# A change to a kernel

A Trainium2 kernel in Tile for eight cores. Each change is traced through the code before it is run; then its result is given, and at the end why.

## The inputs

From the reference program:

~~~python
D_MODEL = 1024
BATCH = 1
SEQ = 256
DEPTH = 2
N_MIXERS = 2
EPS = 1e-6
A_HEADS = 16
A_KV_HEADS = 4
A_HEAD_DIM = D_MODEL // A_HEADS
A_GROUP = A_HEADS // A_KV_HEADS
A_QKV_DIM = (A_HEADS + 2 * A_KV_HEADS) * A_HEAD_DIM
WINDOW = 128
ROPE_THETA = 10000.0
B_HEADS = 8
B_HEAD_DIM = D_MODEL // B_HEADS
B_KEY_DIM = B_HEADS * B_HEAD_DIM
B_IN_DIM = 4 * B_KEY_DIM + 2 * B_HEADS
CONV_WIDTH = 4
CHUNK = 64
D_FF = 3584
N_EXPERTS = 8
TOP_K = 2
kernel_name = "hybrid_swa_sink_gdn_moe"
_drawn_inputs = setup_float32
def setup_float32(seed: int = 0) -> dict:
    key = jax.random.key(0)
    ks = iter(jax.random.split(key, 32))
    n_a = (DEPTH + 1) // 2
    n_b = DEPTH // 2
    def normal(shape, scale):
        return jax.random.normal(next(ks), shape, jnp.float32) * scale
    def gain(shape):
        return 1.0 + 0.02 * jax.random.normal(next(ks), shape, jnp.float32)
    x = jax.random.normal(next(ks), (BATCH, SEQ, D_MODEL), jnp.float32)
    dt = jnp.exp(jax.random.uniform(next(ks), (n_b, B_HEADS), jnp.float32, math.log(1e-3), math.log(1e-1)))
    dt_bias = dt + jnp.log(-jnp.expm1(-dt))
    a_log = jnp.log(jax.random.uniform(next(ks), (n_b, B_HEADS), jnp.float32, 1.0, 16.0))
    return {
        'x': x,
        'a_norm': gain((n_a, D_MODEL)),
        'a_w_qkv': normal((n_a, D_MODEL, A_QKV_DIM), D_MODEL ** -0.5),
        'a_b_qkv': normal((n_a, A_QKV_DIM), 0.02),
        'a_sinks': normal((n_a, A_HEADS), 1.0),
        'a_w_o': normal((n_a, A_HEADS * A_HEAD_DIM, D_MODEL), (A_HEADS * A_HEAD_DIM) ** -0.5),
        'f_norm': gain((n_a, D_MODEL)),
        'f_w_gate': normal((n_a, D_MODEL, D_FF), D_MODEL ** -0.5),
        'f_w_up': normal((n_a, D_MODEL, D_FF), D_MODEL ** -0.5),
        'f_w_down': normal((n_a, D_FF, D_MODEL), D_FF ** -0.5),
        'b_norm': gain((n_b, D_MODEL)),
        'b_w_in': normal((n_b, D_MODEL, B_IN_DIM), D_MODEL ** -0.5),
        'b_conv_w': normal((n_b, CONV_WIDTH, 3 * B_KEY_DIM), CONV_WIDTH ** -0.5),
        'b_a_log': a_log,
        'b_dt_bias': dt_bias,
        'b_o_norm': gain((n_b, B_HEAD_DIM)),
        'b_w_o': normal((n_b, B_KEY_DIM, D_MODEL), B_KEY_DIM ** -0.5),
        'm_norm': gain((n_b, D_MODEL)),
        'm_w_router': normal((n_b, D_MODEL, N_EXPERTS), D_MODEL ** -0.5),
        'm_w_gate': normal((n_b, N_EXPERTS, D_MODEL, D_FF), D_MODEL ** -0.5),
        'm_w_up': normal((n_b, N_EXPERTS, D_MODEL, D_FF), D_MODEL ** -0.5),
        'm_w_down': normal((n_b, N_EXPERTS, D_FF, D_MODEL), D_FF ** -0.5),
        'final_norm': gain((D_MODEL,)),
    }
def setup_float32(seed=0):
    import zlib
    import numpy as np
    out = dict(_drawn_inputs(seed))
    spreads = {}
    factors = {}
    for name, (base, spread) in spreads.items():
        noise = np.random.default_rng([zlib.crc32(name.encode()), seed]).standard_normal(out[name].shape)
        drawn = base * np.exp(spread * noise) if base else spread * noise
        out[name] = __import__('jax').numpy.asarray(drawn.astype(out[name].dtype))
    for name, factor in factors.items():
        out[name] = (out[name] * factor).astype(out[name].dtype)
    return out
def setup_inputs():
    return {k: jnp.asarray(v).astype(jnp.bfloat16) for k, v in setup_float32(0).items()}
~~~

## The kernel

This version passes the check below.

~~~python
import math
import numpy as np
import concourse.bass as bass
from concourse import mybir
from concourse.kernels.custom_comms.mesh import tile_mesh_allgather_device, tile_mesh_alltoall_device
G = [list(range(8))]
ALL = ("core_a", "core_b", "hbm")
BF = mybir.dt.bfloat16
F32 = mybir.dt.float32
H = mybir.dt.float16
ALU = mybir.AluOpType
AF = mybir.ActivationFunctionType
AX = mybir.AxisListType
EPS = 1e-6
NEG = -1e30
def input_shard_spec():
    return {
        "a_w_o": (None, None, ALL),
        "a_sinks": (None, ALL),
        "f_norm": (None, ALL),
        "f_w_gate": (None, None, ALL),
        "f_w_up": (None, None, ALL),
        "f_w_down": (None, ALL, None),
        "b_norm": (None, ALL),
        "b_a_log": (None, ALL),
        "b_dt_bias": (None, ALL),
        "b_w_o": (None, None, ALL),
        "m_w_router": (None, ALL, None),
        "m_w_gate": (None, ALL, None, None),
        "m_w_up": (None, ALL, None, None),
        "m_w_down": (None, ALL, None, None),
    }
def _consts():
    p = np.arange(128)
    ident = np.eye(128, dtype=np.float32)
    tri = (p[:, None] <= p[None, :]).astype(np.float32)
    stri = (p[:, None] < p[None, :]).astype(np.float32)
    def blk(n):
        return (p[:, None] // n == p[None, :] // n).astype(np.float32)
    upper = stri
    lower = stri.T
    u16 = -upper * blk(16)
    l16 = -lower * blk(16)
    offs = []
    for n in (32, 64, 128):
        m = blk(n) - blk(n // 2)
        offs += [upper * m, lower * m]
    mprev = np.where(p[None, :] > p[:, None], 0.0, NEG).astype(np.float32)
    mcur = np.where(p[None, :] <= p[:, None], 0.0, NEG).astype(np.float32)
    ones = np.ones((128, 128), np.float32)
    cb = np.stack([ident, stri, ones, mprev, mcur], 1)
    cf = np.stack([ident, tri, tri, upper, lower, u16, l16] + offs, 1)
    inv = 1.0 / (10000.0 ** (np.arange(0, 64, 2, dtype=np.float32) / 64))
    ang = np.arange(256, dtype=np.float32)[:, None] * inv[None, :]
    c, s = np.cos(ang), np.sin(ang)
    C = np.concatenate([c, c], 1).reshape(2, 128, 1, 64).repeat(3, 2).transpose(1, 0, 2, 3)
    S = np.concatenate([-s, s], 1).reshape(2, 128, 1, 64).repeat(3, 2).transpose(1, 0, 2, 3)
    rope = np.stack([C, S], 1).reshape(128, 2, 384).astype(np.float32)
    eye8 = np.eye(8, dtype=np.float32)[:, None, :].repeat(128, 1)
    return cb, cf, rope, eye8
class Arena:
    def __init__(self, pool):
        self.pool, self.placed, self.n, self.held = pool, [], 0, {}
    def reserve(self, key, nbytes, life):
        self.held[key] = self._place(nbytes, life)
    def __call__(self, shape, dt, name, life):
        size = int(np.prod(shape[1:])) * (4 if dt == F32 else 2)
        self.n += 1
        off = self.held.pop(name) if name in self.held else self._place(size, life)
        return self.pool.tile(list(shape), dt, name=f"{name}_{self.n}", offset=off)
    def _place(self, size, life):
        size = (size + 31) // 32 * 32
        a, b = life
        busy = sorted((o, o + z) for o, z, c, d in self.placed if not (d < a or c > b))
        off = 0
        for lo, hi in busy:
            if off + size <= lo:
                break
            off = max(off, hi)
        self.placed.append((off, size, a, b))
        return off
    @property
    def extent(self):
        return max(o + z for o, z, _, _ in self.placed)
def kernel(tc, ins, outs):
    nc = tc.nc
    out = outs[0]
    cb_np, cf_np, rope_np, eye_np = _consts()
    import ml_dtypes
    cb_d = nc.inline_tensor(cb_np.astype(ml_dtypes.bfloat16), name="cb_d")
    cf_d = nc.inline_tensor(cf_np, name="cf_d")
    rope_d = nc.inline_tensor(rope_np, name="rope_d")
    eye_d = nc.inline_tensor(eye_np, name="eye_d")
    pid = nc.partition_id()
    from contextlib import ExitStack
    with ExitStack() as st:
        A = Arena(st.enter_context(tc.sbuf_pool(name="arena", bufs=1)))
        ps = st.enter_context(tc.psum_pool(name="ps", bufs=1))
        def pmm():
            return ps.tile([128, 2, 256], F32, name="mm", tag="mm", bufs=4)
        def ptr(shape, dt):
            return ps.tile(shape, dt, name="tr", tag="tr", bufs=2)
        def psm(shape):
            return ps.tile(shape, F32, name="sm", tag="sm", bufs=2)
        MM = nc.tensor.matmul
        for nm in ("mg", "mu"):
            A.reserve(nm, 57344, (0, 9))
        for c in range(7):
            A.reserve(f"md{c}", 8192, (8, 10))
        A.reserve("he", 14336, (9, 10))
        x_sb = A([128, 2, 1024], BF, "x_sb", (0, 1))
        xv = ins["x"][0, :, :].rearrange("(t p) d -> p t d", p=128)
        nc.sync.dma_start(out=x_sb[:, 0, :], in_=xv[:, 0, :])
        nc.scalar.dma_start(out=x_sb[:, 1, :], in_=xv[:, 1, :])
        cb = A([128, 5, 128], BF, "cb", (0, 11))
        nc.sync.dma_start(out=cb[:], in_=cb_d[:, :, :])
        rows = A([32, 128], BF, "rows", (0, 1))
        nc.scalar.dma_start(out=rows[0:8, :], in_=ins["a_norm"][0, :].rearrange("(k p) -> k p", p=128))
        wq = A([128, 8, 256], BF, "wq", (0, 1))
        wv_ = ins["a_w_qkv"][0, :, :].rearrange("(k p) c -> p k c", p=128)
        nc.sync.dma_start(out=wq[:, :, 0:128], in_=wv_[:, :, bass.ds(pid * 128, 128)])
        kvoff = (pid // 2) * 64
        nc.sync.dma_start(out=wq[:, :, 128:192], in_=wv_[:, :, bass.ds(kvoff + 1024, 64)])
        nc.sync.dma_start(out=wq[:, :, 192:256], in_=wv_[:, :, bass.ds(kvoff + 1280, 64)])
        biasb = A([128, 256], BF, "biasb", (0, 1))
        bq = ins["a_b_qkv"]
        nc.scalar.dma_start(out=biasb[:, 0:128], in_=bq[0:1, bass.ds(pid * 128, 128)].broadcast_to([128, 128]))
        nc.scalar.dma_start(out=biasb[:, 128:192], in_=bq[0:1, bass.ds(kvoff + 1024, 64)].broadcast_to([128, 64]))
        nc.scalar.dma_start(out=biasb[:, 192:256], in_=bq[0:1, bass.ds(kvoff + 1280, 64)].broadcast_to([128, 64]))
        rope = A([128, 2, 384], F32, "rope", (0, 1))
        nc.sync.dma_start(out=rope[:], in_=rope_d[:, :, :])
        sinkb = A([128, 2], BF, "sinkb", (0, 1))
        nc.scalar.dma_start(out=sinkb[:], in_=ins["a_sinks"][0:1, :].broadcast_to([128, 2]))
        xo = A([128, 2, 128], BF, "xo", (0, 2))
        nc.scalar.dma_start(out=xo[:], in_=xv[:, :, bass.ds(pid * 128, 128)])
        wo = A([128, 8, 128], BF, "wo", (0, 2))
        nc.sync.dma_start(out=wo[:], in_=ins["a_w_o"][0, :, :].rearrange("(k p) c -> p k c", p=128))
        nc.scalar.dma_start(out=rows[8:16, :], in_=ins["m_norm"][0, :].rearrange("(k p) -> k p", p=128))
        nc.scalar.dma_start(out=rows[16:17, :], in_=ins["f_norm"][0:1, :])
        nc.scalar.dma_start(out=rows[17:18, :], in_=ins["b_norm"][0:1, :])
        nc.scalar.dma_start(out=rows[18:19, :], in_=ins["b_o_norm"][0:1, :])
        nc.scalar.dma_start(out=rows[19:20, :], in_=ins["m_norm"][0:1, bass.ds(pid * 128, 128)])
        for j in range(3):
            nc.scalar.dma_start(out=rows[20 + 4 * j:24 + 4 * j, :],
                                in_=ins["b_conv_w"][0, :, bass.ds(pid * 128 + j * 1024, 128)])
        cf = A([128, 13, 128], F32, "cf", (0, 6))
        nc.sync.dma_start(out=cf[:], in_=cf_d[:, :, :])
        oneh = A([128, 8], F32, "oneh", (0, 8))
        nc.scalar.dma_start(out=oneh[:], in_=eye_d[bass.ds(pid, 1), :, :].rearrange("a p e -> (a p) e"))
        alog = A([128, 2], BF, "alog", (0, 6))
        nc.scalar.dma_start(out=alog[:, 0:1], in_=ins["b_a_log"][0:1, :].broadcast_to([128, 1]))
        nc.scalar.dma_start(out=alog[:, 1:2], in_=ins["b_dt_bias"][0:1, :].broadcast_to([128, 1]))
        fnb = A([128, 128], BF, "fnb", (0, 11))
        nc.scalar.dma_start(out=fnb[:], in_=ins["final_norm"][bass.ds(pid * 128, 128)].unsqueeze(0).broadcast_to([128, 128]))
        wr = A([128, 8], BF, "wr", (0, 7))
        nc.scalar.dma_start(out=wr[:], in_=ins["m_w_router"][0, :, :])
        ch = A([128, 128], H, "ch", (0, 11))
        nc.vector.tensor_copy(ch[:], cb[:, 0, :])
        identh = ch[:]
        identb, strib, onesb = cb[:, 0, :], cb[:, 1, :], cb[:, 2, :]
        identf, trif, causf, upf, lof = (cf[:, i, :] for i in range(5))
        wg = A([128, 8, 448], BF, "wg", (0, 3))
        nc.sync.dma_start(out=wg[:], in_=ins["f_w_gate"][0, :, :].rearrange("(k p) c -> p k c", p=128))
        wu = A([128, 8, 448], BF, "wu", (0, 3))
        nc.sync.dma_start(out=wu[:], in_=ins["f_w_up"][0, :, :].rearrange("(k p) c -> p k c", p=128))
        wd = A([112, 4, 1024], BF, "wd", (0, 3))
        nc.sync.dma_start(out=wd[:], in_=ins["f_w_down"][0, :, :].rearrange("(j p) c -> p j c", p=112))
        win = A([128, 8, 4, 128], BF, "win", (0, 5))
        wiv = ins["b_w_in"][0, :, :].rearrange("(k p) c -> p k c", p=128)
        for j in range(4):
            nc.sync.dma_start(out=win[:, :, j, :], in_=wiv[:, :, bass.ds(pid * 128 + j * 1024, 128)])
        wba = A([128, 8, 16], BF, "wba", (0, 5))
        nc.sync.dma_start(out=wba[:], in_=wiv[:, :, 4096:4112])
        wob = A([128, 8, 128], BF, "wob", (0, 7))
        nc.sync.dma_start(out=wob[:], in_=ins["b_w_o"][0, :, :].rearrange("(k p) c -> p k c", p=128))
        eps = A([128, 1], F32, "eps", (0, 11))
        nc.vector.memset(eps[:], EPS)
        lnq = A([128, 1], F32, "lnq", (0, 11))
        nc.vector.memset(lnq[:], math.log(128 ** -0.5))
        iot = A([128, 256], F32, "iot", (0, 8))
        nc.gpsimd.iota(iot[:], pattern=[[1, 256]], base=0, channel_multiplier=0, allow_small_or_imprecise_dtypes=True)
        onef = A([128, 1], F32, "onef", (0, 11))
        nc.vector.memset(onef[:], 1.0)
        mg = A([128, 8, 3584], BF, "mg", (0, 9))
        mu = A([128, 8, 3584], BF, "mu", (0, 9))
        mgv = ins["m_w_gate"][0, 0, :, :].rearrange("(k p) c -> p k c", p=128)
        muv = ins["m_w_up"][0, 0, :, :].rearrange("(k p) c -> p k c", p=128)
        mdv = ins["m_w_down"][0, 0, :, :].rearrange("(j p) c -> p j c", p=128)
        for c in range(7):
            sl = slice(c * 512, (c + 1) * 512)
            nc.sync.dma_start(out=mg[:, :, sl], in_=mgv[:, :, sl])
            nc.sync.dma_start(out=mu[:, :, sl], in_=muv[:, :, sl])
        rp = ptr([128, 32], BF)
        nc.tensor.transpose(rp[:], rows[:], identb[0:32, 0:32])
        cols = A([128, 32], F32, "cols", (0, 11))
        nc.vector.tensor_copy(cols[:], rp[:])
        def rstd_of(ss, n, name, ph, shape=(128, 2)):
            lt = A(list(shape), F32, name + "l", ph)
            nc.scalar.activation(lt[:], ss, AF.Ln, bias=eps[:], scale=1.0 / n)
            rt = A(list(shape), F32, name + "r", ph)
            nc.scalar.activation(rt[:], lt[:], AF.Exp, scale=-0.5)
            return rt
        ssx = A([128, 2], F32, "ssx", (1, 1))
        junk = A([128, 1024], BF, "junk", (0, 11))
        for t in range(2):
            nc.scalar.activation(junk[:], x_sb[:, t, :], AF.Square, accum_out=ssx[:, t:t + 1])
        rx = rstd_of(ssx[:], 1024, "rx", (1, 1))
        xT = A([128, 8, 256], H, "xT", (1, 1))
        for k in range(8):
            tp = ptr([128, 256], BF)
            for t in range(2):
                nc.tensor.transpose(tp[:, t * 128:(t + 1) * 128], x_sb[:, t, k * 128:(k + 1) * 128], identb)
            nc.vector.tensor_scalar(xT[:, k, :], tp[:], cols[:, k:k + 1], None, ALU.mult)
        qp = pmm()
        qkv = A([128, 2, 256], F32, "qkv", (1, 1))
        for t in range(2):
            for k in range(8):
                MM(qp[:, t, :], xT[:, k, t * 128:(t + 1) * 128], wq[:, k, :], start=(k == 0), stop=(k == 7))
            nc.vector.scalar_tensor_tensor(qkv[:, t, :], qp[:, t, :], rx[:, t:t + 1], biasb[:], ALU.mult, ALU.add)
        q6 = qkv[:, :, 0:192].rearrange("p t (h f) -> p t h f", f=64)
        r1 = A([128, 2, 192], F32, "r1", (1, 1))
        r2 = A([128, 2, 192], F32, "r2", (1, 1))
        C = rope[:, 0, :].rearrange("p (t c) -> p t c", t=2)
        S = rope[:, 1, :].rearrange("p (t c) -> p t c", t=2)
        nc.vector.tensor_tensor(r1[:], qkv[:, :, 0:192], C, ALU.mult)
        for t in range(2):
            src = qkv[:, t, 0:192].rearrange("p (h f) -> p h f", f=64)
            dst = r2[:, t, :].rearrange("p (h f) -> p h f", f=64)
            sv = S[:, t, :].rearrange("p (h f) -> p h f", f=64)
            nc.gpsimd.tensor_tensor(dst[:, :, 0:32], src[:, :, 32:64], sv[:, :, 0:32], ALU.mult)
            nc.gpsimd.tensor_tensor(dst[:, :, 32:64], src[:, :, 0:32], sv[:, :, 32:64], ALU.mult)
        qk = A([128, 2, 192], H, "qk", (1, 1))
        nc.vector.tensor_tensor(qk[:], r1[:], r2[:], ALU.add)
        v_sb = A([128, 2, 64], H, "v_sb", (1, 1))
        nc.scalar.copy(v_sb[:], qkv[:, :, 192:256])
        qT = A([128, 256], H, "qT", (1, 1))
        kT = A([128, 256], H, "kT", (1, 1))
        tq = ptr([128, 2, 256], H)
        for t in range(2):
            ts = slice(t * 128, (t + 1) * 128)
            nc.tensor.transpose(tq[:, 0, ts], qk[:, t, 0:128], identh)
            nc.tensor.transpose(tq[0:64, 1, ts], qk[:, t, 128:192], identh)
            nc.tensor.transpose(tq[64:128, 1, ts], qk[:, t, 128:192], identh)
        nc.vector.tensor_copy(qT[:], tq[:, 0, :])
        nc.scalar.copy(kT[:], tq[:, 1, :])
        nsink = A([128, 2], F32, "nsink", (1, 1))
        nc.vector.tensor_scalar(nsink[:], sinkb[:], -1.0, None, ALU.mult)
        op_ = pmm()
        for b in range(2):
            nk = 128 * (b + 1)
            qs = slice(b * 128, (b + 1) * 128)
            sp = [pmm(), pmm()]
            mx = A([128, 2], F32, "mx", (1, 1))
            den = A([128, 4], F32, "den", (1, 1))
            for h in range(2):
                hs = slice(h * 64, (h + 1) * 64)
                MM(sp[h][:, 0, 0:nk], qT[hs, qs], kT[hs, 0:nk], start=True, stop=False)
                if b == 1:
                    MM(sp[h][:, 0, 0:256], identb, cb[:, 3:5, :].rearrange("p a b -> p (a b)"), start=False, stop=True)
                else:
                    MM(sp[h][:, 0, 0:128], identb, cb[:, 4, :], start=False, stop=True)
                nc.vector.tensor_reduce(mx[:, h:h + 1], sp[h][:, 0, 0:nk], AX.X, ALU.max)
                nc.vector.tensor_scalar(mx[:, h:h + 1], mx[:, h:h + 1], -0.125, nsink[:, h:h + 1], ALU.mult, ALU.min)
                pr = A([128, 256], H, "pr", (1, 1))
                nc.scalar.activation(pr[:, 0:nk], sp[h][:, 0, 0:nk], AF.Exp, bias=mx[:, h:h + 1], scale=0.125, accum_out=den[:, h:h + 1])
                nc.scalar.activation(den[:, 2 + h:3 + h], sinkb[:, h:h + 1], AF.Exp, bias=mx[:, h:h + 1], scale=1.0)
                nc.vector.tensor_tensor(den[:, h:h + 1], den[:, h:h + 1], den[:, 2 + h:3 + h], ALU.add)
                nc.vector.reciprocal(den[:, h:h + 1], den[:, h:h + 1])
                nc.vector.tensor_scalar(pr[:, 0:nk], pr[:, 0:nk], den[:, h:h + 1], None, ALU.mult)
                tp = ptr([128, 256], H)
                pT = A([128, 256], H, "pT", (1, 1))
                for c in range(b + 1):
                    nc.tensor.transpose(tp[:, c * 128:(c + 1) * 128], pr[:, c * 128:(c + 1) * 128], identh)
                nc.vector.tensor_copy(pT[:, 0:nk], tp[:, 0:nk])
                for c in range(b + 1):
                    MM(op_[hs, 0, qs], v_sb[:, c, :], pT[:, c * 128:(c + 1) * 128], start=(c == 0), stop=(c == b))
        oT = A([128, 256], H, "oT", (1, 2))
        nc.vector.tensor_copy(oT[:], op_[:, 0, :])
        oall = A([128, 8, 256], H, "oall", (1, 2))
        tile_mesh_allgather_device(tc, oall[:], oT[:], "R P F -> S P R F", replica_groups=G)
        hp = pmm()
        for k in range(8):
            MM(hp[:, 0, :], wo[:, k, :], oall[:, k, :], start=(k == 0), stop=False)
        for t in range(2):
            MM(hp[:, 0, t * 128:(t + 1) * 128], xo[:, t, :], identb, start=False, stop=(t == 1))
        def emit_h(src, name, ncol, ph):
            msgf = A([128, 130], F32, name + "msg", ph)
            msg = msgf[:].bitcast(H)
            nc.scalar.activation(msg[:, 0:256], src, AF.Copy, scale=cols[:, ncol:ncol + 1])
            sq = A([128, 256], F32, name + "sq", ph)
            nc.vector.tensor_tensor(sq[:], src, src, ALU.mult)
            sp = psm([128, 2])
            for t in range(2):
                MM(sp[:, t:t + 1], sq[:, t * 128:(t + 1) * 128], onef[:], start=True, stop=True)
            nc.vector.tensor_copy(msgf[:, 128:130], sp[:])
            gaf = A([128, 8, 130], F32, name + "ga", ph)
            ga = gaf[:].bitcast(H)
            tile_mesh_allgather_device(tc, gaf[:], msgf[:], "R P F -> S P R F", replica_groups=G)
            ssum = A([128, 2], F32, name + "ss", ph)
            nc.vector.tensor_reduce(ssum[:], gaf[:, :, 128:130].rearrange("p s t -> p t s"), AX.X, ALU.add)
            rc = rstd_of(ssum[:], 1024, name, ph)
            bp = psm([128, 256])
            for t in range(2):
                MM(bp[:, t * 128:(t + 1) * 128], rc[:, t:t + 1].broadcast_to([128, 128]), identf, start=True, stop=True)
            rb = A([128, 256], F32, name + "rb", ph)
            nc.vector.tensor_copy(rb[:], bp[:])
            return ga, rc, rb
        h1 = A([128, 256], F32, "h1", (2, 4))
        nc.vector.tensor_copy(h1[:], hp[:, 0, :])
        ga, rc, rb = emit_h(h1[:], "e1", 16, (2, 3))
        hid = A([112, 4, 256], H, "hid", (3, 3))
        for j in range(4):
            gp = pmm()
            js = slice(j * 112, (j + 1) * 112)
            for w_, i in ((wg, 0), (wu, 1)):
                for k in range(8):
                    MM(gp[0:112, i, :], w_[:, k, js], ga[:, k, 0:256], start=(k == 0), stop=(k == 7))
            t1 = A([112, 2, 256], F32, "t1", (3, 3))
            nc.vector.tensor_tensor(t1[:], gp[0:112, :, :], rb[0:112, :].unsqueeze(1).broadcast_to([112, 2, 256]), ALU.mult)
            sg = A([112, 256], F32, "sg", (3, 3))
            nc.scalar.activation(sg[:], t1[:, 0, :], AF.Silu)
            nc.vector.tensor_tensor(hid[:, j, :], sg[:], t1[:, 1, :], ALU.mult)
        snd = A([128, 8, 256], H, "snd", (3, 4))
        for s2 in range(4):
            dp = pmm()
            for i in range(2):
                s = s2 * 2 + i
                for j in range(4):
                    MM(dp[:, i, :], wd[:, j, s * 128:(s + 1) * 128], hid[:, j, :], start=(j == 0), stop=(j == 3))
            if s2 % 2:
                nc.scalar.copy(snd[:, 2 * s2:2 * s2 + 2, :], dp[:])
            else:
                nc.vector.tensor_copy(snd[:, 2 * s2:2 * s2 + 2, :], dp[:])
        rec = A([128, 8, 256], H, "rec", (3, 4))
        tile_mesh_alltoall_device(tc, rec[:], snd[:], "R P S F -> S P R F", replica_groups=G)
        rp2 = pmm()
        for s in range(8):
            MM(rp2[:, 0, :], identh, rec[:, s, :], start=(s == 0), stop=(s == 7))
        h2 = A([128, 256], F32, "h2", (4, 7))
        nc.vector.tensor_tensor(h2[:], rp2[:, 0, :], h1[:], ALU.add)
        ga, rc, rb = emit_h(h2[:], "e2", 17, (4, 6))
        h2t = A([128, 2, 128], F32, "h2t", (4, 7))
        tp2 = ptr([128, 2, 128], F32)
        for t in range(2):
            nc.tensor.transpose(tp2[:, t, :], h2[:, t * 128:(t + 1) * 128], identf)
        nc.vector.tensor_copy(h2t[:], tp2[:])
        cv = A([128, 3, 260], F32, "cv", (5, 6))
        nc.vector.memset(cv[:, :, 0:4], 0.0)
        z = A([128, 256], F32, "z", (5, 6))
        pab = psm([128, 2, 16])
        for t in range(2):
            for k in range(8):
                MM(pab[:, t, :], ga[:, k, t * 128:(t + 1) * 128], wba[:, k, :], start=(k == 0), stop=(k == 7))
        for j in (1, 0, 2, 3):
            pp = pmm()
            for k in range(8):
                MM(pp[:, 0, :], win[:, k, j, :], ga[:, k, 0:256], start=(k == 0), stop=(k == 7))
            dst = cv[:, j, 4:260] if j < 3 else z[:]
            nc.vector.tensor_tensor(dst, pp[:, 0, :], rb[:], ALU.mult)
        bsel = A([128, 2, 16], F32, "bsel", (5, 6))
        gb = A([128, 2, 2], F32, "gb", (5, 6))
        nc.vector.tensor_tensor(bsel[:].rearrange("p t (c e) -> p (t c) e", e=8), pab[:].rearrange("p t (c e) -> p (t c) e", e=8),
                                oneh[:].unsqueeze(1).broadcast_to([128, 4, 8]), ALU.mult)
        nc.vector.tensor_reduce(gb[:].rearrange("p t c -> p (t c)"), bsel[:].rearrange("p t (c e) -> p (t c) e", e=8), AX.X, ALU.add)
        nc.vector.tensor_tensor(gb[:], gb[:], rc[:].unsqueeze(2).broadcast_to([128, 2, 2]), ALU.mult)
        bet = A([128, 2], F32, "bet", (5, 6))
        nc.scalar.activation(bet[:], gb[:, :, 0], AF.Exp, scale=-1.0)
        nc.vector.tensor_scalar(bet[:], bet[:], 1.0, None, ALU.add)
        nc.vector.reciprocal(bet[:], bet[:])
        af = A([128, 2], F32, "af", (5, 6))
        nc.vector.tensor_copy(af[:], alog[:])
        ea = A([128, 1], F32, "ea", (5, 6))
        nc.scalar.activation(ea[:], af[:, 0:1], AF.Exp)
        xa = A([128, 2], F32, "xa", (5, 6))
        nc.vector.tensor_scalar(xa[:], gb[:, :, 1], af[:, 1:2], None, ALU.add)
        xb = A([128, 2], F32, "xb", (5, 6))
        nc.vector.tensor_scalar(xb[:], xa[:], -1.0, None, ALU.mult)
        nc.vector.tensor_tensor(xb[:], xb[:], xa[:], ALU.min)
        nc.scalar.activation(xb[:], xb[:], AF.Exp)
        nc.scalar.activation(xb[:], xb[:], AF.Ln, bias=1.0)
        nc.vector.scalar_tensor_tensor(xa[:], xa[:], 0.0, xb[:], ALU.max, ALU.add)
        gcol = A([128, 2], F32, "gcol", (5, 6))
        nc.vector.tensor_scalar(gcol[:], xa[:], ea[:], -1.0, ALU.mult, ALU.mult)
        pgc = psm([128, 4])
        MM(pgc[:, 0:2], trif, gcol[:], start=True, stop=True)
        MM(pgc[:, 2:4], onef[:].broadcast_to([128, 128]), gcol[:], start=True, stop=True)
        gc = A([128, 4], F32, "gc", (5, 6))
        nc.vector.tensor_copy(gc[:], pgc[:])
        pgb = pmm()
        for t in range(2):
            ts = slice(t * 128, (t + 1) * 128)
            MM(pgb[:, 0, ts], gcol[:, t:t + 1].broadcast_to([128, 128]), trif, start=True, stop=True)
            MM(pgb[:, 1, ts], bet[:, t:t + 1].broadcast_to([128, 128]), identf, start=True, stop=True)
        gbb = A([128, 2, 256], F32, "gbb", (5, 6))
        nc.vector.tensor_copy(gbb[:], pgb[:])
        egb = A([128, 256], F32, "egb", (5, 6))
        nc.scalar.activation(egb[:], gbb[:, 0, :], AF.Exp)
        ecol = A([128, 4], F32, "ecol", (5, 6))
        nc.scalar.activation(ecol[:, 0:2], gc[:, 0:2], AF.Exp)
        nc.vector.tensor_tensor(ecol[:, 0:2], ecol[:, 0:2], bet[:], ALU.mult)
        nc.vector.tensor_tensor(ecol[:, 2:4], gc[:, 2:4], gc[:, 0:2], ALU.subtract)
        nc.scalar.activation(ecol[:, 2:4], ecol[:, 2:4], AF.Exp)
        ck = A([128, 3, 256], F32, "ck", (5, 6))
        for j in (1, 0, 2):
            wcol = 20 + 4 * j
            nc.vector.tensor_scalar(ck[:, j, :], cv[:, j, 1:257], cols[:, wcol:wcol + 1], None, ALU.mult)
            for w_ in range(1, 4):
                nc.vector.scalar_tensor_tensor(ck[:, j, :], cv[:, j, 1 + w_:257 + w_], cols[:, wcol + w_:wcol + w_ + 1], ck[:, j, :], ALU.mult, ALU.add)
            sgm = A([128, 256], F32, "sgm", (5, 6))
            nc.scalar.activation(sgm[:], ck[:, j, :], AF.Exp, scale=-1.0)
            nc.vector.tensor_scalar(sgm[:], sgm[:], 1.0, None, ALU.add)
            nc.vector.reciprocal(sgm[:], sgm[:])
            nc.vector.tensor_tensor(ck[:, j, :], ck[:, j, :], sgm[:], ALU.mult)
        sqk = A([128, 2, 256], BF, "sqk", (5, 6))
        nc.vector.tensor_tensor(sqk[:], ck[:, 0:2, :], ck[:, 0:2, :], ALU.mult)
        pn = pmm()
        MM(pn[:].rearrange("p a b -> p (a b)"), onesb, sqk[:].rearrange("p a b -> p (a b)"), start=True, stop=True)
        rn = A([128, 2, 256], F32, "rn", (5, 6))
        nc.scalar.activation(rn[:], pn[:], AF.Ln, bias=eps[:])
        nc.scalar.activation(rn[:, 0, :], rn[:, 0, :], AF.Exp, scale=-0.5, bias=lnq[:])
        nc.scalar.activation(rn[:, 1, :], rn[:, 1, :], AF.Exp, scale=-0.5)
        qkn = A([128, 2, 256], H, "qkn", (5, 6))
        nc.vector.tensor_tensor(qkn[:], ck[:, 0:2, :], rn[:], ALU.mult)
        qe = A([128, 256], H, "qe", (5, 6))
        nc.vector.tensor_tensor(qe[:], qkn[:, 0, :], egb[:], ALU.mult)
        vb = A([128, 256], H, "vb", (5, 6))
        nc.scalar.copy(vb[:], ck[:, 2, :])
        def mask_exp(name, src_row, col, maskt):
            d = A([128, 128], F32, name, (5, 6))
            nc.vector.tensor_scalar(d[:], src_row, col, 0.0, ALU.subtract, ALU.min)
            nc.scalar.activation(d[:], d[:], AF.Exp)
            return d
        Ys, At = [], []
        vtok, ktok = [], []
        for c in range(2):
            cs = slice(c * 128, (c + 1) * 128)
            tv = ptr([128, 2, 128], H)
            nc.tensor.transpose(tv[:, 0, :], vb[:, cs], identh)
            vt = A([128, 128], F32, f"vt{c}", (5, 6))
            nc.vector.tensor_scalar(vt[:], tv[:, 0, :], bet[:, c:c + 1], None, ALU.mult)
            vtok.append(vt)
            if c == 0:
                nc.tensor.transpose(tv[:, 1, :], qkn[:, 1, cs], identh)
                kt = A([128, 128], H, "kt0", (5, 6))
                nc.vector.tensor_scalar(kt[:], tv[:, 1, :], ecol[:, 2:3], None, ALU.mult)
                ktok.append(kt)
            gp = pmm()
            MM(gp[:, 0, 0:128], qkn[:, 1, cs], qkn[:, 1, cs], start=True, stop=True)
            MM(gp[:, 0, 128:256], qkn[:, 1, cs], qkn[:, 0, cs], start=True, stop=True)
            du = mask_exp(f"du{c}", gbb[:, 0, cs], gc[:, c:c + 1], None)
            dl = A([128, 128], F32, f"dl{c}", (5, 6))
            nc.vector.tensor_scalar(dl[:], gbb[:, 0, cs], gc[:, c:c + 1], 0.0, ALU.subtract, ALU.max)
            nc.scalar.activation(dl[:], dl[:], AF.Exp, scale=-1.0)
            at = A([128, 128], H, f"at{c}", (5, 6))
            tmp = A([128, 128], F32, f"tmp{c}", (5, 6))
            nc.vector.tensor_tensor(tmp[:], du[:], causf, ALU.mult)
            nc.vector.tensor_tensor(at[:], tmp[:], gp[:, 0, 128:256], ALU.mult)
            At.append(at)
            U = A([128, 128], F32, f"U{c}", (5, 6))
            nc.vector.tensor_tensor(tmp[:], du[:], gbb[:, 1, cs], ALU.mult)
            nc.vector.tensor_tensor(U[:], tmp[:], gp[:, 0, 0:128], ALU.mult)
            L = A([128, 128], F32, f"L{c}", (5, 6))
            nc.vector.scalar_tensor_tensor(L[:], gp[:, 0, 0:128], bet[:, c:c + 1], dl[:], ALU.mult, ALU.mult)
            def b16(name, src, mi):
                t_ = A([128, 128], H, f"{name}{c}", (5, 6))
                nc.vector.tensor_tensor(t_[:], src, cf[:, mi, :], ALU.mult)
                return t_
            Pu, Pl = b16("Pu", U[:], 5), b16("Pl", L[:], 6)
            offU = [b16(f"oU{i}", U[:], 7 + 2 * i) for i in range(3)]
            offL = [b16(f"oL{i}", L[:], 8 + 2 * i) for i in range(3)]
            Xl = A([128, 128], H, f"X{c}_0", (5, 6))
            Yu = A([128, 128], H, f"Y{c}_0", (5, 6))
            nc.vector.tensor_tensor(Xl[:], Pl[:], identf, ALU.add)
            nc.vector.tensor_tensor(Yu[:], Pu[:], identf, ALU.add)
            for lvl in range(3):
                p2 = pmm()
                MM(p2[:, 0, 0:128], Pl[:], Pu[:], start=True, stop=True)
                MM(p2[:, 0, 128:256], Pu[:], Pl[:], start=True, stop=True)
                Pu = A([128, 128], H, f"Pu{c}_{lvl}", (5, 6))
                Pl = A([128, 128], H, f"Pl{c}_{lvl}", (5, 6))
                nc.vector.tensor_copy(Pu[:], p2[:, 0, 0:128])
                nc.vector.tensor_copy(Pl[:], p2[:, 0, 128:256])
                x2 = pmm()
                MM(x2[:, 0, 0:128], Pu[:], Xl[:], start=True, stop=True)
                MM(x2[:, 0, 128:256], Pl[:], Yu[:], start=True, stop=True)
                Xn = A([128, 128], H, f"X{c}_{lvl + 1}", (5, 6))
                Yn = A([128, 128], H, f"Y{c}_{lvl + 1}", (5, 6))
                nc.vector.tensor_tensor(Xn[:], x2[:, 0, 0:128], Xl[:], ALU.add)
                nc.vector.tensor_tensor(Yn[:], x2[:, 0, 128:256], Yu[:], ALU.add)
                Xl, Yu = Xn, Yn
            for lvl in range(3):
                zp = pmm()
                MM(zp[:, 0, 0:128], offU[lvl][:], Xl[:], start=True, stop=True)
                Z = A([128, 128], H, f"Z{c}_{lvl}", (5, 6))
                nc.vector.tensor_copy(Z[:], zp[:, 0, 0:128])
                x2 = pmm()
                MM(x2[:, 0, 128:256], Z[:], Yu[:], start=True, stop=True)
                Yn = A([128, 128], H, f"Ym{c}_{lvl}", (5, 6))
                if lvl < 2:
                    MM(x2[:, 0, 0:128], Yu[:], Z[:], start=True, stop=True)
                    Xn = A([128, 128], H, f"Xm{c}_{lvl}", (5, 6))
                    nc.vector.tensor_tensor(Xn[:], Xl[:], x2[:, 0, 0:128], ALU.subtract)
                    Xl = Xn
                nc.vector.tensor_tensor(Yn[:], Yu[:], x2[:, 0, 128:256], ALU.subtract)
                Yu = Yn
            Ys.append(Yu)
        oTp = pmm()
        R0 = A([128, 128], H, "R0", (5, 6))
        nc.vector.tensor_copy(R0[:], vtok[0][:])
        up = pmm()
        MM(up[:, 0, 0:128], Ys[0][:], R0[:], start=True, stop=True)
        u0 = A([128, 128], H, "u0", (5, 6))
        nc.vector.tensor_copy(u0[:], up[:, 0, 0:128])
        MM(oTp[:, 0, 0:128], u0[:], At[0][:], start=True, stop=True)
        MM(up[:, 0, 128:256], ktok[0][:], u0[:], start=True, stop=True)
        S1 = A([128, 128], H, "S1", (5, 6))
        nc.vector.tensor_copy(S1[:], up[:, 0, 128:256])
        up2 = pmm()
        MM(up2[:, 0, 0:128], qkn[:, 1, 128:256], S1[:], start=True, stop=True)
        R1 = A([128, 128], H, "R1", (5, 6))
        tmpR = A([128, 128], F32, "tmpR", (5, 6))
        nc.vector.tensor_scalar(tmpR[:], up2[:, 0, 0:128], ecol[:, 1:2], None, ALU.mult)
        nc.vector.tensor_tensor(R1[:], vtok[1][:], tmpR[:], ALU.subtract)
        MM(up2[:, 0, 128:256], Ys[1][:], R1[:], start=True, stop=True)
        u1 = A([128, 128], H, "u1", (5, 6))
        nc.vector.tensor_copy(u1[:], up2[:, 0, 128:256])
        MM(oTp[:, 0, 128:256], S1[:], qe[:, 128:256], start=True, stop=False)
        MM(oTp[:, 0, 128:256], u1[:], At[1][:], start=False, stop=True)
        og = A([128, 256], F32, "og", (5, 6))
        nc.vector.tensor_copy(og[:], oTp[:, 0, :])
        osq = A([128, 256], BF, "osq", (5, 6))
        nc.vector.tensor_tensor(osq[:], og[:], og[:], ALU.mult)
        pn2 = pmm()
        MM(pn2[:, 0, :], onesb, osq[:], start=True, stop=True)
        ro = A([128, 256], F32, "ro", (5, 6))
        nc.scalar.activation(ro[:], pn2[:, 0, :], AF.Ln, bias=eps[:], scale=1.0 / 128)
        nc.scalar.activation(ro[:], ro[:], AF.Exp, scale=-0.5)
        zs = A([128, 256], F32, "zs", (5, 6))
        nc.scalar.activation(zs[:], z[:], AF.Exp, scale=-1.0)
        nc.vector.tensor_scalar(zs[:], zs[:], 1.0, None, ALU.add)
        nc.vector.reciprocal(zs[:], zs[:])
        nc.vector.scalar_tensor_tensor(zs[:], zs[:], cols[:, 18:19], z[:], ALU.mult, ALU.mult)
        nc.vector.tensor_tensor(ro[:], ro[:], zs[:], ALU.mult)
        ob = A([128, 256], H, "ob", (6, 7))
        nc.vector.tensor_tensor(ob[:], og[:], ro[:], ALU.mult)
        oball = A([128, 8, 256], H, "oball", (6, 7))
        tile_mesh_allgather_device(tc, oball[:], ob[:], "R P F -> S P R F", replica_groups=G)
        h3p = pmm()
        for k in range(8):
            MM(h3p[:, 0, :], wob[:, k, :], oball[:, k, :], start=(k == 0), stop=(k == 7))
        h3T = A([128, 256], F32, "h3T", (7, 7))
        nc.vector.tensor_tensor(h3T[:], h3p[:, 0, :], h2[:], ALU.add)
        h3tp = pmm()
        for t in range(2):
            for k in range(8):
                MM(h3tp[:, 0, t * 128:(t + 1) * 128], oball[:, k, t * 128:(t + 1) * 128], wob[:, k, :], start=(k == 0), stop=(k == 7))
        h3 = A([128, 256], F32, "h3", (7, 11))
        nc.vector.tensor_tensor(h3[:], h3tp[:, 0, :], h2t[:].rearrange("p t d -> p (t d)"), ALU.add)
        msg3 = A([128, 146], F32, "msg3", (7, 8))
        nc.scalar.copy(msg3[:, 0:128].bitcast(H), h3[:])
        wrf = A([128, 8], F32, "wrf", (0, 7))
        nc.vector.tensor_scalar(wrf[:], wr[:], cols[:, 19:20], None, ALU.mult)
        sq3 = A([128, 256], F32, "sq3", (7, 7))
        nc.vector.tensor_tensor(sq3[:], h3T[:], h3T[:], ALU.mult)
        lp = psm([128, 2, 9])
        for t in range(2):
            ts = slice(t * 128, (t + 1) * 128)
            MM(lp[:, t, 0:8], h3T[:, ts], wrf[:], start=True, stop=True)
            MM(lp[:, t, 8:9], sq3[:, ts], onef[:], start=True, stop=True)
        nc.vector.tensor_copy(msg3[:, 128:146], lp[:].rearrange("p t c -> p (t c)"))
        hxf = A([128, 8, 146], F32, "hx", (7, 8))
        hx = hxf[:].bitcast(H)
        tile_mesh_allgather_device(tc, hxf[:], msg3[:], "R P F -> S P R F", replica_groups=G)
        md = []
        for c in range(7):
            md.append(A([128, 4, 1024], BF, f"md{c}", (8, 10)))
            nc.sync.dma_start(out=md[c][:], in_=mdv[:, c * 4:(c + 1) * 4, :])
        lg = A([128, 2, 9], F32, "lg", (8, 8))
        nc.vector.tensor_reduce(lg[:].rearrange("p t c -> p (t c)"), hxf[:, :, 128:146].rearrange("p s c -> p c s"), AX.X, ALU.add)
        r3 = rstd_of(lg[:, :, 8], 1024, "r3", (8, 8))
        lgs = A([128, 2, 8], F32, "lgs", (8, 8))
        nc.vector.tensor_tensor(lgs[:], lg[:, :, 0:8], r3[:].unsqueeze(2).broadcast_to([128, 2, 8]), ALU.mult)
        top = A([128, 2, 8], F32, "top", (8, 8))
        for t in range(2):
            nc.vector.max(top[:, t, :], lgs[:, t, :])
        own = A([128, 2], F32, "own", (8, 8))
        lsel = A([128, 2, 8], F32, "lsel", (8, 8))
        nc.vector.tensor_tensor(lsel[:], lgs[:], oneh[:].unsqueeze(1).broadcast_to([128, 2, 8]), ALU.mult)
        nc.vector.tensor_reduce(own[:], lsel[:], AX.X, ALU.add)
        msk = A([128, 2], F32, "msk", (8, 8))
        nc.vector.tensor_tensor(msk[:], own[:], top[:, :, 1], ALU.is_ge)
        mskb = A([128, 2], BF, "mskb", (8, 8))
        nc.vector.tensor_copy(mskb[:], msk[:])
        e2 = A([128, 2, 2], F32, "e2", (8, 8))
        nc.vector.tensor_tensor(e2[:, 0, :], own[:], top[:, :, 0], ALU.subtract)
        nc.vector.tensor_tensor(e2[:, 1, :], top[:, :, 1], top[:, :, 0], ALU.subtract)
        nc.scalar.activation(e2[:], e2[:], AF.Exp)
        cw = A([128, 2], F32, "cw", (8, 8))
        nc.vector.tensor_scalar(e2[:, 1, :], e2[:, 1, :], 1.0, None, ALU.add)
        nc.vector.reciprocal(e2[:, 1, :], e2[:, 1, :])
        nc.vector.tensor_tensor(cw[:], e2[:, 0, :], e2[:, 1, :], ALU.mult)
        nc.vector.tensor_tensor(cw[:], cw[:], msk[:], ALU.mult)
        mr = A([128, 2], F32, "mr", (8, 8))
        nc.vector.tensor_tensor(mr[:], msk[:], r3[:], ALU.mult)
        pp_ = psm([128, 2])
        MM(pp_[:, 0:1], strib, mskb[:, 0:1], start=True, stop=True)
        MM(pp_[:, 1:2], strib, mskb[:, 1:2], start=True, stop=False)
        MM(pp_[:, 1:2], onesb, mskb[:, 0:1], start=False, stop=True)
        pos = A([128, 2], F32, "pos", (8, 8))
        nc.vector.tensor_copy(pos[:], pp_[:])
        sel = A([128, 2, 256], H, "sel", (8, 8))
        selc = A([128, 2, 256], H, "selc", (8, 8))
        for t in range(2):
            nc.vector.tensor_scalar(sel[:, t, :], iot[:], pos[:, t:t + 1], mr[:, t:t + 1], ALU.is_equal, ALU.mult)
            nc.vector.tensor_scalar(selc[:, t, :], iot[:], pos[:, t:t + 1], cw[:, t:t + 1], ALU.is_equal, ALU.mult)
        selT = A([128, 2, 256], H, "selT", (8, 11))
        for s in range(2):
            tp = ptr([128, 256], H)
            for t in range(2):
                nc.tensor.transpose(tp[:, t * 128:(t + 1) * 128], selc[:, t, s * 128:(s + 1) * 128], identh)
            nc.vector.tensor_copy(selT[:, s, :], tp[:])
        xg = A([128, 8, 256], H, "xg", (8, 9))
        for k in range(8):
            gp = pmm()
            for t in range(2):
                MM(gp[:, 0, :], hx[:, k, t * 128:(t + 1) * 128], sel[:, t, :], start=(t == 0), stop=(t == 1))
            nc.vector.tensor_scalar(xg[:, k, :], gp[:, 0, :], cols[:, 8 + k:9 + k], None, ALU.mult)
        sge = [A([128, 256], F32, "sge", (9, 9)) for _ in range(3)]
        he = A([128, 28, 256], H, "he", (9, 10))
        for j in range(28):
            gp = pmm()
            js = slice(j * 128, (j + 1) * 128)
            for w_, i in ((mg, 0), (mu, 1)):
                for k in range(8):
                    MM(gp[:, i, :], w_[:, k, js], xg[:, k, :], start=(k == 0), stop=(k == 7))
            sg = sge[j % 3]
            nc.scalar.activation(sg[:], gp[:, 0, :], AF.Silu)
            nc.vector.tensor_tensor(he[:, j, :], sg[:], gp[:, 1, :], ALU.mult)
        yT = A([128, 8, 256], H, "yT", (10, 11))
        for half in range(2):
            dps = [pmm(), pmm()]
            for c in range(7):
                mdt = md[c]
                for s in range(4):
                    for jj in range(4):
                        j = c * 4 + jj
                        MM(dps[s // 2][:, s % 2, :], mdt[:, jj, half * 512 + s * 128:half * 512 + (s + 1) * 128], he[:, j, :],
                           start=(j == 0 and s % 2 == 0), stop=(j == 27), skip_group_check=True)
            for i in range(2):
                nc.vector.tensor_copy(yT[:, half * 4 + 2 * i:half * 4 + 2 * i + 2, :], dps[i][:])
        y = A([128, 2, 1024], H, "y", (11, 11))
        for s in range(2):
            for k2 in range(4):
                tp = ptr([128, 256], H)
                for i in range(2):
                    nc.tensor.transpose(tp[:, i * 128:(i + 1) * 128], yT[:, 2 * k2 + i, s * 128:(s + 1) * 128], identh)
                nc.vector.tensor_copy(y[:, s, k2 * 256:(k2 + 1) * 256], tp[:])
        snd2 = A([128, 8, 256], H, "snd2", (11, 11))
        for t in range(2):
            for hf in range(2):
                dp = pmm()
                for s in range(2):
                    MM(dp[:].rearrange("p a b -> p (a b)"), selT[:, s, t * 128:(t + 1) * 128], y[:, s, hf * 512:(hf + 1) * 512], start=(s == 0), stop=(s == 1))
                nc.vector.tensor_copy(snd2[:, hf * 4:(hf + 1) * 4, t * 128:(t + 1) * 128],
                                      dp[:].rearrange("p a (b d) -> p (a b) d", d=128))
        rec2 = A([128, 8, 256], H, "rec2", (11, 11))
        tile_mesh_alltoall_device(tc, rec2[:], snd2[:], "R P S F -> S P R F", replica_groups=G)
        fp = pmm()
        for s in range(8):
            MM(fp[:, 0, :], identh, rec2[:, s, :], start=(s == 0), stop=(s == 7))
        h4 = A([128, 256], F32, "h4", (11, 11))
        nc.vector.tensor_tensor(h4[:], fp[:, 0, :], h3[:], ALU.add)
        msg4 = A([128, 130], F32, "msg4", (11, 11))
        ss4 = A([128, 2], F32, "ss4", (11, 11))
        for t in range(2):
            nc.scalar.activation(junk[:, 0:128], h4[:, t * 128:(t + 1) * 128], AF.Square, accum_out=ss4[:, t:t + 1])
        nc.vector.tensor_copy(msg4[:, 128:130], ss4[:])
        nc.vector.tensor_tensor(msg4[:, 0:128].bitcast(H).rearrange("p (t d) -> p t d", t=2), h4[:].rearrange("p (t d) -> p t d", t=2),
                                fnb[:].unsqueeze(1).broadcast_to([128, 2, 128]), ALU.mult)
        finf = A([128, 8, 130], F32, "fin", (11, 11))
        fin = finf[:].bitcast(H)
        tile_mesh_allgather_device(tc, finf[:], msg4[:], "R P F -> S P R F", replica_groups=G)
        ss5 = A([128, 2], F32, "ss5", (11, 11))
        nc.vector.tensor_reduce(ss5[:], finf[:, :, 128:130].rearrange("p s t -> p t s"), AX.X, ALU.add)
        r5 = rstd_of(ss5[:], 1024, "r5", (11, 11))
        ot = A([128, 2, 1024], BF, "ot", (11, 11))
        ov = out[0, :, :].rearrange("(t p) d -> p t d", p=128)
        for t in range(2):
            nc.vector.tensor_scalar(ot[:, t, :].rearrange("p (s d) -> p s d", d=128), fin[:, :, t * 128:(t + 1) * 128], r5[:, t:t + 1], None, ALU.mult)
            (nc.sync if t == 0 else nc.scalar).dma_start(out=ov[:, t, :], in_=ot[:, t, :])
        assert A.extent <= 205 * 1024, A.extent
~~~

## The check

Each version is built for the chip and then run in the instruction-level simulator with its race detector on. The run must end, and the outputs must be finite and agree with the reference within bounds. A version can fail by a data race, a semaphore race, a deadlock, NaN or inf, wrong values, a read of memory that it has not written, or a refusal by the build. The simulator fills memory that was never written with NaN and refuses most reads of bytes that still belong to an earlier tile. Tile gives a tile its slot at its first write; tiles of one tag take their slots in the order in which the code first writes them, while other ready work may be reordered; a deadlock over slots is found when the kernel is built. The race detector takes semaphore waits and drains, with what follows from them, as order. Queue order serves between TensorE's matmuls and transposes, except in the row-tile case below; on another engine it does not order a compute instruction's write after an earlier compute instruction's read, whatever the distance. It also counts as data races, when nothing orders them, two engines on one PSUM bank and 32-partition quadrant, reads included; two matmuls from different row tiles of one tiling mode into one bank and quadrant; and two Pool instructions in which different Q7 cores both read or both write the same 16 partitions, the cores being counted from each operand's start partition. A wait on an engine's compute instruction covers its earlier compute instructions. Most reads of SBUF or PSUM bytes last written under another tensor's name are refused, padding included.

## Change 1, to the kernel above

~~~diff
--- before.py
+++ after.py
@@ -186,10 +186,17 @@
         mgv = ins["m_w_gate"][0, 0, :, :].rearrange("(k p) c -> p k c", p=128)
         muv = ins["m_w_up"][0, 0, :, :].rearrange("(k p) c -> p k c", p=128)
         mdv = ins["m_w_down"][0, 0, :, :].rearrange("(j p) c -> p j c", p=128)
+        stream = []
         for c in range(7):
             sl = slice(c * 512, (c + 1) * 512)
-            nc.sync.dma_start(out=mg[:, :, sl], in_=mgv[:, :, sl])
-            nc.sync.dma_start(out=mu[:, :, sl], in_=muv[:, :, sl])
+            stream.append((mg[:, :, sl], mgv[:, :, sl]))
+            stream.append((mu[:, :, sl], muv[:, :, sl]))
+        def pump(after, n):
+            for _ in range(min(n, len(stream))):
+                dst, src = stream.pop(0)
+                d = nc.sync.dma_start(out=dst, in_=src)
+                tc.add_manual_dep(d.ins, after.ins.name,
+                                  mybir.DependencyInfo(mybir.DependencyClass.Sync, mybir.DependencyReason.DATA), reason="pace")
         rp = ptr([128, 32], BF)
         nc.tensor.transpose(rp[:], rows[:], identb[0:32, 0:32])
         cols = A([128, 32], F32, "cols", (0, 11))
@@ -319,7 +326,9 @@
             nc.vector.tensor_tensor(t1[:], gp[0:112, :, :], rb[0:112, :].unsqueeze(1).broadcast_to([112, 2, 256]), ALU.mult)
             sg = A([112, 256], F32, "sg", (3, 3))
             nc.scalar.activation(sg[:], t1[:, 0, :], AF.Silu)
-            nc.vector.tensor_tensor(hid[:, j, :], sg[:], t1[:, 1, :], ALU.mult)
+            m_ = nc.vector.tensor_tensor(hid[:, j, :], sg[:], t1[:, 1, :], ALU.mult)
+            if j < 3:
+                pump(m_, 1)
         snd = A([128, 8, 256], H, "snd", (3, 4))
         for s2 in range(4):
             dp = pmm()
@@ -356,7 +365,8 @@
             for k in range(8):
                 MM(pp[:, 0, :], win[:, k, j, :], ga[:, k, 0:256], start=(k == 0), stop=(k == 7))
             dst = cv[:, j, 4:260] if j < 3 else z[:]
-            nc.vector.tensor_tensor(dst, pp[:, 0, :], rb[:], ALU.mult)
+            m_ = nc.vector.tensor_tensor(dst, pp[:, 0, :], rb[:], ALU.mult)
+            pump(m_, 3)
         bsel = A([128, 2, 16], F32, "bsel", (5, 6))
         gb = A([128, 2, 2], F32, "gb", (5, 6))
         nc.vector.tensor_tensor(bsel[:].rearrange("p t (c e) -> p (t c) e", e=8), pab[:].rearrange("p t (c e) -> p (t c) e", e=8),
@@ -574,9 +584,10 @@
         md = []
         for c in range(7):
             md.append(A([128, 4, 1024], BF, f"md{c}", (8, 10)))
-            nc.sync.dma_start(out=md[c][:], in_=mdv[:, c * 4:(c + 1) * 4, :])
+            stream.append((md[c][:], mdv[:, c * 4:(c + 1) * 4, :]))
         lg = A([128, 2, 9], F32, "lg", (8, 8))
-        nc.vector.tensor_reduce(lg[:].rearrange("p t c -> p (t c)"), hxf[:, :, 128:146].rearrange("p s c -> p c s"), AX.X, ALU.add)
+        m_ = nc.vector.tensor_reduce(lg[:].rearrange("p t c -> p (t c)"), hxf[:, :, 128:146].rearrange("p s c -> p c s"), AX.X, ALU.add)
+        pump(m_, 99)
         r3 = rstd_of(lg[:, :, 8], 1024, "r3", (8, 8))
         lgs = A([128, 2, 8], F32, "lgs", (8, 8))
         nc.vector.tensor_tensor(lgs[:], lg[:, :, 0:8], r3[:].unsqueeze(2).broadcast_to([128, 2, 8]), ALU.mult)
@@ -606,9 +617,21 @@
         MM(pp_[:, 0:1], strib, mskb[:, 0:1], start=True, stop=True)
         MM(pp_[:, 1:2], strib, mskb[:, 1:2], start=True, stop=False)
         MM(pp_[:, 1:2], onesb, mskb[:, 0:1], start=False, stop=True)
+        cnt = psm([128, 1])
+        for t in range(2):
+            MM(cnt[:], onesb, mskb[:, t:t + 1], start=(t == 0), stop=(t == 1))
+        cnti = A([128, 1], mybir.dt.int32, "cnti", (8, 9))
+        nc.vector.tensor_scalar(cnti[:], cnt[:], 1.0, None, ALU.max)
+        shp = {}
+        for eng in (nc.tensor, nc.scalar, nc.vector):
+            n_ = eng.value_load(cnti[0:1, 0:1], min_val=1, max_val=256)
+            shp[eng] = eng.shape_register(0)
+            eng.move_shape([shp[eng]], [((1, n_),)])
+        def dyn(eng, ap):
+            return ap.shape_from_register(shp[eng])
         pos = A([128, 2], F32, "pos", (8, 8))
         nc.vector.tensor_copy(pos[:], pp_[:])
-        sel = A([128, 2, 256], H, "sel", (8, 8))
+        sel = A([128, 2, 256], BF, "sel", (8, 8))
         selc = A([128, 2, 256], H, "selc", (8, 8))
         for t in range(2):
             nc.vector.tensor_scalar(sel[:, t, :], iot[:], pos[:, t:t + 1], mr[:, t:t + 1], ALU.is_equal, ALU.mult)
@@ -619,24 +642,27 @@
             for t in range(2):
                 nc.tensor.transpose(tp[:, t * 128:(t + 1) * 128], selc[:, t, s * 128:(s + 1) * 128], identh)
             nc.vector.tensor_copy(selT[:, s, :], tp[:])
-        xg = A([128, 8, 256], H, "xg", (8, 9))
+        xg = A([128, 8, 256], BF, "xg", (8, 9))
         for k in range(8):
             gp = pmm()
             for t in range(2):
-                MM(gp[:, 0, :], hx[:, k, t * 128:(t + 1) * 128], sel[:, t, :], start=(t == 0), stop=(t == 1))
-            nc.vector.tensor_scalar(xg[:, k, :], gp[:, 0, :], cols[:, 8 + k:9 + k], None, ALU.mult)
+                MM(dyn(nc.tensor, gp[:, 0, :]), hx[:, k, t * 128:(t + 1) * 128], dyn(nc.tensor, sel[:, t, :]), start=(t == 0), stop=(t == 1))
+            nc.vector.tensor_scalar(dyn(nc.vector, xg[:, k, :]), dyn(nc.vector, gp[:, 0, :]), cols[:, 8 + k:9 + k], None, ALU.mult)
         sge = [A([128, 256], F32, "sge", (9, 9)) for _ in range(3)]
-        he = A([128, 28, 256], H, "he", (9, 10))
+        for sg in sge:
+            nc.gpsimd.memset(sg[:], 0.0)
+        he = A([128, 28, 256], BF, "he", (9, 10))
         for j in range(28):
             gp = pmm()
             js = slice(j * 128, (j + 1) * 128)
             for w_, i in ((mg, 0), (mu, 1)):
                 for k in range(8):
-                    MM(gp[:, i, :], w_[:, k, js], xg[:, k, :], start=(k == 0), stop=(k == 7))
+                    MM(dyn(nc.tensor, gp[:, i, :]), w_[:, k, js], dyn(nc.tensor, xg[:, k, :]), start=(k == 0), stop=(k == 7))
             sg = sge[j % 3]
-            nc.scalar.activation(sg[:], gp[:, 0, :], AF.Silu)
+            nc.scalar.activation(dyn(nc.scalar, sg[:]), dyn(nc.scalar, gp[:, 0, :]), AF.Silu)
             nc.vector.tensor_tensor(he[:, j, :], sg[:], gp[:, 1, :], ALU.mult)
         yT = A([128, 8, 256], H, "yT", (10, 11))
+        nc.gpsimd.memset(yT[:], 0.0)
         for half in range(2):
             dps = [pmm(), pmm()]
             for c in range(7):
@@ -644,10 +670,10 @@
                 for s in range(4):
                     for jj in range(4):
                         j = c * 4 + jj
-                        MM(dps[s // 2][:, s % 2, :], mdt[:, jj, half * 512 + s * 128:half * 512 + (s + 1) * 128], he[:, j, :],
+                        MM(dyn(nc.tensor, dps[s // 2][:, s % 2, :]), mdt[:, jj, half * 512 + s * 128:half * 512 + (s + 1) * 128], dyn(nc.tensor, he[:, j, :]),
                            start=(j == 0 and s % 2 == 0), stop=(j == 27), skip_group_check=True)
-            for i in range(2):
-                nc.vector.tensor_copy(yT[:, half * 4 + 2 * i:half * 4 + 2 * i + 2, :], dps[i][:])
+            for i in range(4):
+                nc.vector.tensor_copy(dyn(nc.vector, yT[:, half * 4 + i, :]), dyn(nc.vector, dps[i // 2][:, i % 2, :]))
         y = A([128, 2, 1024], H, "y", (11, 11))
         for s in range(2):
             for k2 in range(4):
~~~

### Trace

**1. The hunks.**
- Hunk 1: the 14 `mg`/`mu` loads go into a list `stream`. `pump` issues them on the SP queue with a Sync edge to a named instruction.
- Hunk 2: `pump(m_, 1)` for j = 0..2 of the FFN loop.
- Hunk 3: `pump(m_, 3)` after each of the four projection products.
- Hunk 4: the `md` loads join `stream` and are pumped after the `lg` reduce.
- Hunk 5: `cnt` (tag `sm`), `cnti` (int32), register loads and shape registers on three engines, the helper `dyn`; `sel` becomes BF.
- Hunk 6: `xg` and `he` become BF; matmuls, the `xg` evacuation and Silu take register-held free sizes; `sg` is zeroed on Pool; the `he` product is left as it was.
- Hunk 7: `yT` is zeroed on Pool; down-projection matmuls and `yT` copies become dynamic.

**2. Is every expert weight loaded?** `stream` starts with 14 pairs. The FFN loop pops 3, leaving 11. The projection loop pops 3, 3, 3 and then `min(3, 2)` = 2, leaving 0. The `md` loop appends 7 and `pump(m_, 99)` pops all 7. All 21 loads are issued before the trace reaches their readers, so none of these tiles is read unwritten.

**3. Can the pacing edges form a cycle?** Each DMA is tied to a vector instruction traced earlier. That instruction reads `sg`/`t1`, `pp`/`rb` or `hxf`, and none of these comes from `mg`, `mu` or `md`. The DMA writes into reserved ranges: `mg`/`mu` for life (0, 9), `md` for (8, 10). The `lg` reduce does not need an `md` slot. With the edge read as "the DMA waits for the instruction" there is no cycle, and the weights' readers still have their data dependency on the DMA. This closes on the dataflow.

**4. `cnt` and its pool.** Tag `sm` has 2 slots. `pp_` takes one and `cnt` the next, after `lp` and the tile before it have been evacuated. `cnt` is read by `cnti`, `pp_` by `pos`; nothing traced later asks for `sm`. The two `cnt` matmuls go to one element per partition, flags start then stop, so the sum is the token count of both halves. The operands are both BF and the sums are integers up to 256, exact in fp32. No deadlock and no wrong count.

**5. `cnti` size.** `Arena.__call__` charges 2 bytes per element for any dtype but F32, so an int32 is charged 2 while it takes 4. `_place` rounds to 32 bytes, so the 4 bytes fit their place. `tensor_scalar` reads PSUM once and writes SBUF, which is legal for VectorE. Each engine loads `cnti[0:1, 0:1]`, which has been written. The growth is 32 bytes.

**6. Is n columns enough?** `pos` is a prefix count, so selected tokens hold positions 0..cnt-1, and n = max(cnt, 1). With top-2 of 8 experts over 256 tokens, the eight counts sum to about 512, a mean near 64. At most two cores could have n = 256 (ties aside); at least most cores have n well below 256. This matters for each full-width read downstream.

**7. `xg`.** The gather matmul writes `gp[:, 0, 0:n]`, the vector op reads the same n columns and writes `xg[:, k, 0:n]`. The later matmuls read `dyn(nc.tensor, xg[:, k, :])`, again n columns. Producer and consumer widths agree. The fp16 `hx` against BF `sel` mixes two 16-bit dtypes, as `xT` (H) against `wq` (BF) does elsewhere. BF rounding of `r3` and of `xg` costs roughly 2^-9 relative, comparable with BF weights. No fault here.

**8. The expert loop, j = 0.** `gp = pmm()` takes one of 4 `mm` slots. For i = 0 and 1 the writes are `MM(dyn(nc.tensor, gp[:, i, :]), ...)`, that is `gp[:, 0, 0:n]` and `gp[:, 1, 0:n]`. Silu reads `gp[:, 0, 0:n]` and writes `sg[0:n]`. Then comes the unchanged line:

`nc.vector.tensor_tensor(he[:, j, :], sg[:], gp[:, 1, :], ALU.mult)`

It reads `sg[0:256]` and `gp[:, 1, 0:256]`. Who wrote the tail n..255 of each?

For `sg`, `nc.gpsimd.memset(sg[:], 0.0)` wrote all 256 columns of each of the three tiles, so that tail is initialised under its own name.

For `gp[:, 1, n:256]`, no instruction of this tile writes it. `start=True` clears the has_written bits of the bank, not the data: the Trainium skill's PSUM page says that bytes of the region which the matmul does not write keep their old data. The bytes therefore hold whatever an earlier tile of tag `mm` left. The eight gather tiles in between, two per slot, write only half 0, so half 1 still holds bytes of phases 5 to 7, for example of `pgb`, `pn` or a `dp`, or was never written.

**9. Does the zero in `sg` rescue the read?** It makes the product zero if the stale word is finite, and nobody reads `he`'s tail, since the down matmul takes `dyn(nc.tensor, he[:, j, :])`. So the arithmetic would be harmless. The check, however, refuses the read itself: bytes that still belong to an earlier tile, or last written under another tensor's name. Values do not enter into that. With n about 64, some 192 columns of half 1 are such bytes on every partition.

**10. A middle and the last trip.** At j = 4 the slot returns to one used by j = 0, whose half-1 tail was again never written by a matmul, and the tile is a new one. j = 27 is the same. Any core with n < 256 meets it at j = 0 already, on every schedule, because the tail has no writer whatever the order.

**11. The remaining places.** `yT` is zeroed in full by Pool in SBUF and then overwritten in n columns; the transposes read all 256, so tails are zeros under its own name. The `yT` copies read only the n columns of `dps` that the matmuls wrote. In `dps`, `start` only for s % 2 == 0 clears the bank; the odd half's first matmul finds clear bits and overwrites its n columns. Downstream, `selT` has zeros for positions at or above cnt. These close.

**12. Forecast.** Pacing, counts and the `yT` path hold. The one full-width reader of a partly written tile is the `he` product on `gp[:, 1, :]`, certain at j = 0 on any core with n < 256. The printed lines show no writer for that tail, so the expected end is a refused read of another tile's PSUM bytes. What stays open is how the register-shape calls are built, which the printed lines leave out.

Verdict before the run: it reads memory that it has not written, or goes out of bounds (chance of passing: 14 in 100).

### Result

The version read memory that it had not written, or went out of bounds.

~~~text
concourse.bass_interp.WorkerFailure: Worker process crashed during simulation: 1 (exit code 1), 2 (exit code 1), 3 (exit code 1), 4 (exit code 1), 5 (exit code 1), 6 (exit code 1), 7 (exit code 1), 8 (exit code 1)
Worker 1 raised RuntimeError: Attempt to read data for psum tensor mm_1196 (id: 91) accessed memory that's potentially conflicting with
- mm_712 (line 100, id: 43)
(The other workers' errors are in this exception's `raised`, and on stderr.)
~~~

## Trying a fix

Step 8 found this. Counting PSUM tiles in code order, id 91, `mm_1196`, is the first expert `gp`; id 43, `mm_712`, is `pn`, which filled half 1. Line 100 is likely `pmm`. The full-width product needs a zero-tailed SBUF copy of the up half's n columns.

~~~diff
--- before.py
+++ after.py
@@ -649,5 +649,5 @@
                 MM(dyn(nc.tensor, gp[:, 0, :]), hx[:, k, t * 128:(t + 1) * 128], dyn(nc.tensor, sel[:, t, :]), start=(t == 0), stop=(t == 1))
             nc.vector.tensor_scalar(dyn(nc.vector, xg[:, k, :]), dyn(nc.vector, gp[:, 0, :]), cols[:, 8 + k:9 + k], None, ALU.mult)
-        sge = [A([128, 256], F32, "sge", (9, 9)) for _ in range(3)]
+        sge = [A([128, 256], F32, "sge", (9, 9)) for _ in range(6)]
         for sg in sge:
             nc.gpsimd.memset(sg[:], 0.0)
@@ -661,5 +661,7 @@
             sg = sge[j % 3]
             nc.scalar.activation(dyn(nc.scalar, sg[:]), dyn(nc.scalar, gp[:, 0, :]), AF.Silu)
-            nc.vector.tensor_tensor(he[:, j, :], sg[:], gp[:, 1, :], ALU.mult)
+            ug = sge[3 + j % 3]
+            nc.vector.tensor_copy(dyn(nc.vector, ug[:]), dyn(nc.vector, gp[:, 1, :]))
+            nc.vector.tensor_tensor(he[:, j, :], sg[:], ug[:], ALU.mult)
         yT = A([128, 8, 256], H, "yT", (10, 11))
         nc.gpsimd.memset(yT[:], 0.0)
~~~

The copy reads only columns the up matmuls wrote, in the register-shaped form `yT` already uses. The existing memset loop zeroes all six tiles, so the product reads only initialised SBUF and stays fp32-exact. Three tiles add 3072 bytes in phase 9; the recounted extent, near 200000 to 206000, stays below 209920. The down projection and `yT` path have not run to the end, so a second fault could still show. Chance of passing: 85 in 100.

The patched version passed the check.

The run confirms that the product no longer reads unwritten PSUM, and that the 3072 added bytes keep the extent within the assertion; it prints no extent, so "near 200000 to 206000" stays an estimate. The patch cures the fault and keeps the change whole, at one more vector copy a trip. The printed lines do not show that the SBUF copy is needed: since `he` is read in n columns alone, a product narrowed to n columns would also avoid the stale bytes, but that form was not tried. What stays exact in fp32 is the copy; the product is still rounded to BF in `he`. No hunk was tested alone, and the patched version was not run on a chip.

## Why change 1 failed

The deciding rule is the check's: most reads of bytes last written under another tile's name are refused, whatever becomes of the value. The Trainium skill's PSUM page adds that unwritten bytes of a cleared region keep their old data. Before the change the matmuls wrote all 256 columns.

A chip would not be harmed: the tail product lands in `he` columns from n up, which `dyn(nc.tensor, he[:, j, :])` never reads. So the patch removes the read that the check refuses, but changes no output value on a chip.

The trace in hindsight. The forecast was right, by the true cause; step 8 decided it, and steps 9 and 10 rightly put the refusal at j = 0. Step 8's example of "a `dp`" does not fit its "phases 5 to 7": the first `dp` loop belongs to phase 3, the other comes after the expert loop. Its "two per slot" and step 10's "the slot returns to one used by j = 0" rest on a guess at slot rotation, which the code does not fix. Step 1 puts the zeroing of `yT` in hunk 7; the diff has that line at the end of hunk 6, and nothing in the forecast rests on it. The patched version settles the register-shape doubt of step 12 for the forms it uses, and keeps the pacing, `cnt` and `yT` code, which steps 3, 4 and 11 closed.

To carry over. When a change narrows matmul outputs to a register-held count, check every later reader of the same PSUM tile: one left at full width, where nothing else wrote the tail, reads columns that no instruction of that tile wrote, even if the result is never used.
